# A change to a kernel

A Trainium2 kernel in raw Bass. Each change is traced through the code before it is run; then its result is given, and at the end why.

## The inputs

From the reference program:

~~~python
D_MODEL = 1024
BATCH = 1
SEQ = 512
DEPTH = 2
CHUNK = 64
N_EVEN = (DEPTH + 1) // 2
N_ODD = DEPTH // 2
D_MIX = D_MODEL
D_A = D_MIX // 2
A_HEADS = 8
A_HEAD_DIM = D_A // A_HEADS
A_CONV = 4
LRU_C = 8.0
D_B = D_MIX // 2
B_GROUPS = 8
B_GROUP_DIM = D_B // B_GROUPS
SGU_BLOCK = 128
N_HEADS = 16
HEAD_DIM = D_MODEL // N_HEADS
N_PREV_CHUNKS = 8
BAND = (N_PREV_CHUNKS + 1) * CHUNK
MAX_REL = 256
N_REL = 2 * MAX_REL + 1
D_FF = 2752
FFN_CONV = 3
EPS = 1e-6
NEG_INF = -1e30
kernel_name = "hybrid_rglru_sgu_bandattn_convffn"
~~~

The reference program's inputs, by name, type and shape:

~~~text
x: float32 [1, 512, 1024]
norm_ab: float32 [1, 1024]
w_in_ab: float32 [1, 1024, 2048]
lru_conv_w: float32 [1, 4, 512]
lru_conv_b: float32 [1, 512]
lru_gate_r_w: float32 [1, 8, 64, 64]
lru_gate_r_b: float32 [1, 512]
lru_gate_i_w: float32 [1, 8, 64, 64]
lru_gate_i_b: float32 [1, 512]
lru_lambda: float32 [1, 512]
sgu_ln_g: float32 [1, 512]
sgu_ln_b: float32 [1, 512]
sgu_w: float32 [1, 8, 128, 128]
sgu_b: float32 [1, 8, 128]
w_out_ab: float32 [1, 1024, 1024]
norm_attn: float32 [1, 1024]
w_qkv: float32 [1, 1024, 3072]
rel_bias: float32 [1, 16, 513]
w_o: float32 [1, 1024, 1024]
norm_ffn: float32 [2, 1024]
ffn_w_up: float32 [2, 1024, 5504]
ffn_conv_w: float32 [2, 3, 5504]
ffn_conv_b: float32 [2, 5504]
ffn_w_down: float32 [2, 2752, 1024]
norm_final: float32 [1024]
~~~

## The kernel

This version passes the check below. Parts that the changes do not touch are left out, as marked.

~~~python
from contextlib import ExitStack
import numpy as np
import concourse.bass as bass
from concourse import mybir
F32 = mybir.dt.float32
F32R = mybir.dt.float32r
ACT = mybir.ActivationFunctionType
ALU = mybir.AluOpType
P = 128
D = 1024
T = 512
KT = D // P
CHUNK = 64
HEADS, HD = 16, 64
PAIRS = HEADS // 2
# ... lines 16 to 26 left out
RAW = 6
RING = 3
UNIT = KT * P
# ... lines 30 to 43 left out
U_V = U_QKV
U_QK0 = U_V + 4
U_PAIR = U_QK0 + 2
U_LATE = U_PAIR + 3 * PAIRS - 3
U_WO = U_QKV + 3 * PAIRS
# ... lines 49 to 53 left out
TURNS = UNITS // RAW - 3
# ... lines 55 to 71 left out
ROOT_BANKS = [2, 5]
AG_BANKS = [3, 5, 0, 1]
SGU_BANKS = [4, 6, 7]
# ... lines 75 to 82 stand in the diff
CONV_BANKS = [3, 4]
# ... lines 84 to 99 stand in the diff
TURN_BANK = 4
# ... lines 101 to 107 stand in the diff
SCORE_GROUPS = [[(3, 0)], [(2, 0), (0, 384)], [(1, 0)]]
SCORE_STEPS = [(hh, i) for hh in range(2) for group in SCORE_GROUPS for i, _ in group]
P_OFF = [0, 128, 384, 768]
P_COLS = 1280
TR_GROUPS = [[(hh, i, j) for i, j in blocks] for hh in range(2)
# ... lines 113 to 115 left out
TR_EACH = len(TR_GROUPS)
# ... lines 117 to 119 left out
FIRST_UNROLLED, LAST_UNROLLED = 15 * RAW, 22 * RAW
# ... lines 121 to 130 left out
def trunk(nc, x_in, weights, params, rel_rev, ln_g, ln_b, sgu_b, gain_row, out):
    ctx = ExitStack()
    with ctx:
# ... lines 134 to 148 left out
        raw = persistent("raw", [P, RAW, UNIT], F32)
# ... lines 150 to 161 left out
        psums = small[:, 10:18]
# ... lines 163 to 211 left out
        with ExitStack() as phase:
            def att_mem(name, shape, dt):
                return phase.enter_context(nc.sbuf_tensor(name, shape, dt))
            vo = att_mem("vo", [P, PAIRS, 2, T], F32R)
# ... lines 216 to 225 left out
            p_sb = att_mem("p_sb", [P, 2, P_COLS], F32)
# ... lines 227 to 233 left out
        bank = [ctx.enter_context(nc.psum_tensor(f"bank{i}", [P, T], F32)) for i in range(8)]
# ... lines 235 to 237 left out
        raw_in = [sem(f"raw_in{i}") for i in range(RAW)]
# ... lines 239 to 266 left out
        v_mm, v_hi_done, v_lo_done, vw_mm, vw_out, wo_mm = (
            sem(n) for n in ("v_mm", "v_hi_done", "v_lo_done", "vw_mm", "vw_out", "wo_mm"))
        qkv_out, qk_hi, qk_lo, score_mm, score_out, exp_done, p_norm = (
            sem(n) for n in ("qkv_out", "qk_hi", "qk_lo", "score_mm", "score_out", "exp_done", "p_norm"))
        ptr_mm, ptr_hi, ptr_lo, av_mm, o_half, o_sum, o_hi, o_lo, rsum_inv = (
            sem(n) for n in ("ptr_mm", "ptr_hi", "ptr_lo", "av_mm", "o_half", "o_sum", "o_hi", "o_lo", "rsum_inv"))
# ... lines 273 to 278 left out
            return par[:, bass.ds(m + (C_GAIN + norm * KT), 1)] if not isinstance(m, int) \
                else par[:, C_GAIN + norm * KT + m:C_GAIN + norm * KT + m + 1]
        def lru_par(m, k):
# ... lines 282 to 307 stand in the diff
            return (TR_BANKS if c < PAIRS - 1 else LATE_TR_BANKS)[t]
        def vw_count(c, n):
            return 4 * c + [0, 2, 1, 3][n] + 1 if c < EARLY else 4 * EARLY + 2 * (c - EARLY) + n + 1
# ... lines 311 to 315 left out
        def transposed(buf, t):
            if t == TR_EACH - 1:
                return buf[:, :, 1024:1280]
            return buf[:, t // 2, 512 * (t % 2):512 * (t % 2) + 512]
        def transposed_bank(c, t):
            src = bank[tr_bank(c, t)][:]
            return src.rearrange("p (h n) -> p h n", h=2) if t == TR_EACH - 1 else src
# ... lines 323 to 332 left out
        def _(sp):
            def load_unit(c, turn=0):
                n = c + RAW * turn
                if c >= RAW or not isinstance(turn, int):
                    sp.wait_ge(w_lo, n - (RAW - 1))
                at = weights[n] if isinstance(n, int) else weights[bass.ds(n, 1)].rearrange("u p c -> (u p) c")
                sp.dma_start(raw[:, c % RAW, :], at).then_inc(raw_in[c % RAW], 16)
# ... lines 340 to 349 left out
            for c in range(U_BV[0], RAW):
                load_unit(c)
# ... lines 352 to 358 left out
            for c in range(RAW, 2 * RAW + 3):
                load_unit(c)
            sp.wait_ge(ext_done, 1)
            sp.dma_start(ext_d, ext[:]).then_inc(ext_out, 16)
            load_unit(2 * RAW + 3)
            sp.wait_ge(ext_out, 16)
            sp.dma_start(bias_d, bass.AP(ext_d.tensor, P - 1, [[EXT, HEADS], [-1, P], [1, T]])).then_inc(bias_out, 16)
            for c in range(2 * RAW + 4, 3 * RAW):
                load_unit(c)
# ... lines 368 to 374 left out
            def load_turned(c, hh):
                sp.wait_ge(p_stored[hh], 16 * c + 16)
                sp.wait_ge(av_mm, 2 * c)
                for b in range(4):
                    sp.dma_start(pt[32 * b:32 * b + 32, hh].rearrange("p (a n) -> p a n", a=4),
                                 bass.AP(p_d.tensor, hh * P * P_COLS + b * QUARTER,
                                         [[P_COLS, 32], [32 * P_COLS, 4], [1, QUARTER]])).then_inc(p_in[hh], 16)
            with sp.Fori(0, FIRST_UNROLLED // RAW - 3) as turn:
                for c in range(3 * RAW, 4 * RAW):
# ... lines 384 to 398 stand in the diff
                for c in range(3 * RAW, 4 * RAW):
                    load_unit(c, turn)
            sp.wait_ge(w_used, U_DOWN[1])
            sp.dma_start(gain_rows, bass.AP(gain_row.tensor, D // 2, [[0, P], [1, D // 2]])).then_inc(gain_in, 16)
            sp.wait_ge(blocks_done, MT_ROW)
            for c in range(RAW * (TURNS + 2), UNITS):
                load_unit(c)
                n = c - RAW * (TURNS + 2)
# ... lines 407 to 424 left out
        def _(pool):
# ... lines 426 to 430 left out
            def split_lo(c, turn=0):
                pool.wait_ge(w_hi, c + 1 + RAW * turn)
                low, high = (w[:, c % RING].rearrange("p k c -> p (k c)") for w in (wl, wh))
                nc.gpsimd.tensor_tensor(low[:, 0:FIRST], raw[:, c % RAW, 0:FIRST], high[:, 0:FIRST], ALU.subtract
                                        ).then_inc(w_half, 1)
                nc.gpsimd.tensor_tensor(low[:, FIRST:], raw[:, c % RAW, FIRST:], high[:, FIRST:],
                                        ALU.subtract).then_inc(w_lo, 1)
# ... lines 438 to 464 left out
            for c in range(4, 7):
                split_lo(c)
            conv_lo(0)
            conv_lo(1)
            split_lo(7)
            conv_lo(2)
            conv_lo(3)
            for c in range(8, 13):
                split_lo(c)
            v_split_lo(0)
            split_lo(13)
            v_split_lo(1)
            pool.wait_ge(raw_in[U_SGU % RAW], 16 * (U_SGU // RAW + 1))
            pool.wait_ge(w_lo, 14)
            pool.wait_ge(v_lo, 2)
            nc.gpsimd.memset(raw[CHUNK:P, U_SGU % RAW].rearrange("p (g i) -> p g i", g=GROUPS)[:, :, 0:CHUNK],
                             0.0).then_inc(sgu_masked, 1)
            pool.wait_ge(sgu_masked, 1)
            split_lo(14)
            split_lo(U_SGU)
            split_lo(16)
            y_split_lo(0)
            y_split_lo(1)
            split_lo(17)
            y_split_lo(2)
            y_split_lo(3)
            split_lo(18)
            y_split_lo(4)
            y_split_lo(5)
            split_lo(19)
            y_split_lo(6)
            y_split_lo(7)
            split_lo(20)
            assert U_OUT == 3 * RAW
            for c in range(U_OUT + 3, 4 * RAW):
                split_lo(c)
            with pool.Fori(1, FIRST_UNROLLED // RAW - 3) as turn:
                for c in range(3 * RAW, 4 * RAW):
                    split_lo(c, turn)
# ... lines 504 to 508 left out
            def q_split_lo(c):
                pool.wait_ge(qk_hi, 2 * c + 1)
                nc.gpsimd.tensor_tensor(ql[:], q_sb[:], qh[:], ALU.subtract).then_inc(ql_pool, 1)
# ... lines 512 to 525 stand in the diff
                    split_lo(c, turn)
            for c in range(RAW * (TURNS + 3), UNITS):
                split_lo(c)
        @block.scalar
        def _(act):
            def split_hi(c, turn=0):
                if c >= UNITS:
                    return
                act.wait_ge(raw_in[c % RAW], 16 * (c // RAW + 1) + 16 * turn)
                if c == U_SGU:
                    act.wait_ge(sgu_masked, 1)
                if c >= RING:
                    act.wait_ge(w_used, c - (RING - 1) + RAW * turn)
                nc.scalar.activation(wh[:, c % RING].rearrange("p k c -> p (k c)"), raw[:, c % RAW],
                                     ACT.Copy).then_inc(w_hi, 1)
# ... lines 541 to 556 left out
            def statistics(norm, table=None, unit=None):
# ... lines 558 to 562 left out
                if unit is not None:
                    split_hi(unit)
                act.wait_ge(spread_mm, 1)
                nc.scalar.activation(rstd[:], bank[STAT_BANK][:], ACT.Copy).then_inc(rstd_done, 1)
            def wide_statistics(norm, unit=None):
                act.wait_ge(x_acc, norm * KT + KT)
                nc.scalar.activation(acch, acc[:], ACT.Copy).then_inc(wide_hi, 1)
                if unit is not None:
                    split_hi(unit)
# ... lines 572 to 603 left out
            split_hi(4)
# ... lines 605 to 614 left out
            split_hi(6)
# ... lines 616 to 619 left out
            split_hi(7)
# ... lines 621 to 642 left out
            split_hi(8)
# ... lines 644 to 652 left out
            split_hi(9)
            for m in range(MT_A):
                nc.scalar.activation(decay[:, m], rec[:, m], ACT.Exp, scale=lru_rate[:, m:m + 1]).then_inc(decay_done, 1)
            split_hi(10)
# ... lines 657 to 664 left out
            split_hi(11)
# ... lines 666 to 674 left out
            split_hi(12)
# ... lines 676 to 692 left out
            split_hi(13)
# ... lines 694 to 698 left out
            split_hi(14)
            gelu_up(2)
            split_hi(U_SGU)
            gelu_up(3)
            gelu_gate(0)
            split_hi(16)
            split_y(0)
            gelu_gate(1)
            split_hi(17)
            for s in range(1, 5):
                split_y(s)
            split_hi(18)
            split_y(5)
            gelu_gate(2)
            split_hi(19)
# ... lines 714 to 716 left out
            split_hi(20)
            def residual_tiles(first_unit, stage):
                for m in range(KT):
                    split_hi(first_unit + m + 3)
# ... lines 721 to 723 left out
            def ffn(layer):
                base = U_UP[layer]
                def gate_up(j, turn):
                    split_hi(base + 2 * j + 3 + layer, turn)
                    if layer == 0:
                        split_hi(base + 2 * j + 4, turn)
                    act.wait_ge(conv_done[layer], 2 * j + 1 + RAW * turn)
                    nc.scalar.activation(cg[:], bank[CONV_BANKS[0]][:], ACT.Silu).then_inc(silu_done[layer], 1)
                    if layer:
                        split_hi(base + 2 * j + 5, turn)
# ... lines 734 to 740 left out
                if layer == 0:
                    split_hi(base + 2 * FF_PAIRS + 3)
# ... lines 743 to 748 left out
                def down(mm, turn):
                    for u in range(3):
                        split_hi(base + 3 * mm + u + 3, turn)
# ... lines 752 to 756 left out
                if layer == 0:
                    wide_statistics(stage + 1, U_V + 3)
                    preload(ACT.Exp)
                    split_hi(U_QK0)
# ... lines 761 to 763 left out
            def load_bias(c):
                if c >= 2:
                    act.wait_ge(score_out, 8 * (c - 1))
# ... lines 767 to 777 left out
            def split_second_v(n):
                act.wait_ge(vw_out, vw_count(EARLY - 1, n))
                nc.scalar.activation(v_part(1, n, 0), by_head(v_sum[:, n]), ACT.Copy).then_inc(v_hi_done, 1)
            def split_qk(c, which):
# ... lines 782 to 789 stand in the diff
                                         accum_out=psums[:, 4 * hh + i:4 * hh + i + 1]).then_inc(exp_done, 1)
            def split_transposed(c, t):
# ... lines 792 to 795 left out
            def half_o(c, hh):
                act.wait_ge(av_mm, 2 * c + hh + 1)
                half, other = slice(HD * hh, HD * hh + HD), slice(HD * (1 - hh), HD * (1 - hh) + HD)
                if hh == 0 and c >= 1:
                    act.wait_ge(o_lo, c)
                nc.scalar.activation(o_sb[half], bank[av_bank(c, hh)][other, :], ACT.Copy).then_inc(o_half, 1)
            def split_o(c):
                act.wait_ge(o_sum, 2 * c + 2)
                nc.scalar.activation(oh[:, c], o_sb[:], ACT.Copy).then_inc(o_hi, 1)
            def normalise(c, hh):
                act.wait_ge(rsum_inv, 2 * c + hh + 1)
                for h, i in SCORE_STEPS:
                    if h == hh:
                        blk = p_sb[:, hh, P_OFF[i]:P_OFF[i] + P * (i + 1)]
                        nc.scalar.activation(blk, blk, ACT.Copy, scale=psums[:, 4 * hh + i:4 * hh + i + 1]
                                             ).then_inc(p_norm, 1)
            def p_split_hi(c, hh):
                act.wait_ge(p_in[hh], 64 * c + 64)
                if c:
                    act.wait_ge(av_mm, 2 * c)
                for n in range(2):
# ... lines 817 to 850 stand in the diff
                split_hi(unit)
                for t in range(TR_EACH):
                    split_transposed(c, t)
                split_hi(unit + 1)
                half_o(c, 0)
# ... lines 856 to 861 stand in the diff
                split_first_v(n)
            split_hi(U_PAIR)
            split_qk(0, 0)
            split_hi(U_PAIR + 1)
            split_qk(0, 1)
            split_hi(U_PAIR + 2)
            for c in range(PAIRS - 1):
                attend(c)
            attend_last(PAIRS - 1)
            for m in range(KT):
# ... lines 872 to 875 left out
                if m in LATE_SPLITS:
                    split_hi(U_UP[1] - 1 + LATE_SPLITS[m])
            wide_statistics(3, U_UP[1] + 3)
            ffn(1)
            for c in range(U_ROWS + 3, UNITS):
                split_hi(c)
# ... lines 882 to 900 left out
        def _(dve):
# ... lines 902 to 908 left out
            ts = nc.vector.tensor_scalar
# ... lines 910 to 928 left out
            def statistics(norm):
# ... lines 930 to 934 left out
                link(ts(stat, var, 1.0 / D, None, ALU.mult))
# ... lines 936 to 956 left out
            def decay_rate():
                rate = bank[LAM_BANK][:, 0:4]
                dve.wait_ge(lam_series, 1)
                link(ts(rate, lru_rate, 0.0, None, ALU.max))
                link(stt(rate, num, 2.0, rate, ALU.mult, ALU.add))
                ts(lru_rate, rate, -8.0, None, ALU.mult).then_inc(rate_done, 1)
                ts(lru_rate2, rate, -16.0, None, ALU.mult).then_inc(rate_done, 1)
# ... lines 964 to 968 left out
            link(ts(lru_rate, lam, -1.0, None, ALU.mult))
            tt(ln_var, lam, lru_rate, ALU.max).then_inc(lam_abs, 1)
            dve.wait_ge(lam_exp, 1)
            link(ts(den, num, 2.0, None, ALU.add))
# ... lines 973 to 975 left out
            link(ts(series, ratio2, 1.0 / 17, None, ALU.mult))
# ... lines 977 to 1023 left out
            link(ts(ext[:, 0:EXT_CLIP], relt[:, 0:1].to_broadcast([HEADS, EXT_CLIP]), -1.0, None, ALU.mult))
            ts(ext[:, EXT_CLIP:EXT], relt[:, 0:EXT - EXT_CLIP], -1.0, None, ALU.mult).then_inc(ext_done, 1)
# ... lines 1026 to 1029 left out
            ts(ln_var, ln_mv[:, :, 1], EPS, None, ALU.add).then_inc(ln_var_done, 1)
# ... lines 1031 to 1041 left out
            link(ts(ln_tmp, ln_tmp, -0.5, 1.5, ALU.mult, ALU.add))
# ... lines 1043 to 1108 left out
            def residual_tiles(first_unit, stage):
                for m in range(KT):
                    dve.wait_ge(w_used, first_unit + m + 1)
# ... lines 1112 to 1114 left out
            def ffn(layer):
# ... lines 1116 to 1118 left out
                def conv(t, turn, u, c, at):
                    dve.wait_ge(w_used, base + t + 1 + RAW * turn)
                    tt(u[:, 2:], bank[UP_BANKS[t % 6]][:], rstd[:], ALU.mult).then_inc(up_free[layer], 1)
                    dve.wait_ge(up_free[layer], t + 1 + RAW * turn)
                    tap = [par[:, bass.ds(at + k, 1)] if not isinstance(at, int) else par[:, at + k:at + k + 1]
                           for k in range(4)]
                    link(ts(c[:], u[:, 2:2 + T], tap[2], tap[3], ALU.mult, ALU.add))
# ... lines 1126 to 1157 left out
                def down(mm, turn):
                    m = mm + 2 * turn
                    dve.wait_ge(w_used, base_d + 3 * mm + 3 + RAW * turn)
# ... lines 1161 to 1172 left out
            def qk_evacuate(c, which):
                dve.wait_ge(w_used, (unit_k if which else unit_q)(c) + 1)
                if c >= 1:
                    if which == 0 and c > 1:
                        dve.wait_ge(ql_pool, c - 1)
                    else:
                        dve.wait_ge(qk_lo, c + which)
                ps = bank[proj_bank(c, which)]
                if which == 0:
                    stt(q_sb[:], ps[:], -(HD ** -0.5), rstd[:], ALU.mult, ALU.mult).then_inc(qkv_out, 1)
                else:
                    tt(k_sb[:], ps[:], rstd[:], ALU.mult).then_inc(qkv_out, 1)
            def qk_split_lo(c, which):
                dve.wait_ge(qk_hi, 2 * c + which + 1)
                hi, lo = (kh, kl) if which else (qh, ql)
                tt(lo[:], (k_sb if which else q_sb)[:], hi[:], ALU.subtract).then_inc(qk_lo, 1)
# ... lines 1189 to 1192 left out
            def second_v_lo(n):
                dve.wait_ge(v_hi_done, 4 + n + 1)
                tt(v_part(1, n, 1), by_head(v_sum[:, n]), v_part(1, n, 0), ALU.subtract).then_inc(v_lo_done, 1)
            def vw_evacuate(c, n):
                if n < (3 if c < EARLY else 1):
                    dve.wait_ge(vw_mm, 3 * c + n + 1 if c < EARLY else 3 * EARLY + c - EARLY + 1)
                else:
                    dve.wait_ge(w_used, unit_vw(c) + 1)
                ps = bank[vw_bank(c, n)][:]
                if c >= EARLY:
                    m = 2 * (c - EARLY) + n
                    ins = tt(x[:, m], x[:, m], ps, ALU.add)
                elif c == 0:
                    ins = ts(v_sum[:, n], ps, rstd_col[:, n:n + 1], None, ALU.mult)
                else:
                    dve.wait_ge(vw_out, vw_count(c - 1, n))
                    ins = stt(v_sum[:, n], ps, rstd_col[:, n:n + 1], v_sum[:, n], ALU.mult, ALU.add)
                ins.then_inc(vw_out, 1)
            def scores(c, g, hh):
                if g == 0 and hh == 0:
                    dve.wait_ge(bias_in[c % 2], 16 * (c // 2 + 1))
                    if c:
                        dve.wait_ge(p_stored[1], 16 * c)
                dve.wait_ge(score_mm, 6 * c + 2 * g + hh + 1)
                nc.vector.memset(gate_word[:, 3 * hh + g:3 * hh + g + 1], 0.0)
                for i, col in SCORE_GROUPS[g]:
                    n = P * (i + 1)
                    nc.vector.tensor_tensor_reduce(
                        out=p_sb[:, hh, P_OFF[i]:P_OFF[i] + n],
                        in0=bank[score_bank(c, g, hh)][:, col:col + n], in1=bias[:, c % 2, hh, T - n:T],
                        scale=1.0, scalar=3.0e38, op0=ALU.add, op1=ALU.min,
                        accum_out=neg_min[:, 4 * hh + i:4 * hh + i + 1]).then_inc(score_out, 1)
            def inverse_sums(c, hh):
# ... lines 1226 to 1238 stand in the diff
                    dve.wait_ge(p_stored[hh], 16 * c)
                if hh:
                    dve.wait_ge(p_turned, 10 * (2 * c + hh))
                for i in range(4):
                    for j in range(i + 1):
                        at = 32 * (TURNED_AT[j] + i - j)
                        blk = p_sb[:, hh, P_OFF[i] + P * j:P_OFF[i] + P * j + P].rearrange("p (b c) -> p b c", b=4)
                        nc.vector.transpose(p_blocks[hh][:, :, at:at + 32], blk).then_inc(p_turned, 1)
            def transposed_split_lo(c, t):
                dve.wait_ge(ptr_hi, t + 1)
                tt(transposed(ptl, t), transposed_bank(c, t), transposed(pth, t), ALU.subtract).then_inc(ptr_lo, 1)
            def o_add(c, hh):
                dve.wait_ge(o_half, 2 * c + hh + 1)
                half = slice(HD * hh, HD * hh + HD)
                tt(o_sb[half], bank[av_bank(c, hh)][half, :], o_sb[half], ALU.add).then_inc(o_sum, 1)
            def o_split_lo(c):
# ... lines 1255 to 1308 stand in the diff
            for n in range(4):
                first_v_lo(n)
            for which in range(2):
                qk_evacuate(0, which)
                qk_split_lo(0, which)
            for c in range(PAIRS - 1):
                attend(c)
            attend_last(PAIRS - 1)
            def late_add(m):
                if m in LATE_ENDS:
                    dve.wait_ge(w_used, U_LATE + 1 + LATE_ENDS[m])
# ... lines 1320 to 1338 left out
            ts(part_eps, row_sums, 1.0 / D, EPS, ALU.mult, ALU.add).then_inc(part_done, 1)
            dve.wait_ge(part_done, 1)
            link(ts(part_half, part_eps, -0.5, None, ALU.mult))
# ... lines 1342 to 1379 left out
        def _(pe):
# ... lines 1381 to 1384 left out
            def tiles(dst, unit, ks, first, last, src=(None, None)):
                mh, ml = src
                slot = unit % RING
                for n, k in enumerate(ks):
# ... lines 1389 to 1391 left out
            def whole(unit, b, turn=0, src=None):
                pe.wait_ge(w_lo, unit + 1 + RAW * turn)
                tiles(bank[b][:], unit, range(KT), True, True, src or (xh, xl)).then_inc(w_used, 1)
            def first_units(unit, banks, norm):
                a, b = bank[banks[0]][:], bank[banks[1]][:]
# ... lines 1397 to 1492 left out
            def gate_items(items):
                slot = U_GATES % RING
                for item in items:
# ... lines 1496 to 1500 left out
                    elif g:
# ... lines 1502 to 1530 left out
            def mix_items(items):
                slot = U_SGU % RING
                for item in items:
# ... lines 1534 to 1538 left out
                    elif item < 3:
# ... lines 1540 to 1560 left out
            def residual_start(unit, banks, src, order, ready):
                for b in range(OUT_AHEAD):
                    pe.wait_ge(w_lo, unit + b + 1)
                    for n, k in enumerate(order[:-1]):
                        if b == 0:
                            ready(n)
                        tiles(bank[banks[b]][:], unit + b, [k], n == 0, False, src)
                ready(KT - 1)
                for b in range(OUT_AHEAD):
                    tiles(bank[banks[b]][:], unit + b, [order[-1]], False, True, src).then_inc(w_used, 1)
# ... lines 1571 to 1579 left out
            def ffn(layer):
# ... lines 1581 to 1597 left out
                def k_tile(dst, m, kt, cols, turn=0):
                    u, k = divmod(kt, KT)
                    slot = (base + 3 * m + u) % RING
                    if k == 0:
                        pe.wait_ge(w_lo, base + 3 * m + u + 1 + RAW * turn)
# ... lines 1603 to 1692 left out
            def project(c, which, ks=range(KT)):
                unit = (unit_k if which else unit_q)(c)
                if ks[0] == 0:
                    pe.wait_ge(w_lo, unit + 1)
                    if which == 0 and c == 1:
# ... lines 1698 to 1704 stand in the diff
                    ins.then_inc(w_used, 1)
# ... lines 1706 to 1712 stand in the diff
                slot = unit % RING
                pe.wait_ge(w_lo, unit + 1)
                for n in range(4):
                    vw_free(c, n)
# ... lines 1717 to 1729 left out
            def early_output(c, n):
                unit = unit_vw(c)
                if n == 0:
                    pe.wait_ge(w_lo, unit + 1)
                    pe.wait_ge(o_lo, EARLY)
                output_half(bank[vw_bank(c, n)][:], unit, n, 0, range(EARLY), True, True
                            ).then_inc(w_used if n else vw_mm, 1)
            def late_output(m, ks):
                for k in ks:
                    n = LATE_STEPS.index((m, k))
                    unit, at = U_LATE + 1 + n // KT, n % KT
                    if at == 0:
                        pe.wait_ge(w_half, unit + 1)
                    if at == FIRST // P:
                        pe.wait_ge(w_lo, unit + 1)
                    ins = product(bank[RES_BANKS[2][m]][:], wh[:, unit % RING, at], wl[:, unit % RING, at],
                                  oh[:, EARLY + k], ol[:, EARLY + k], k == 0, k == EARLY - 1)
                    if at == KT - 1:
                        ins.then_inc(w_used, 1)
                    elif k == EARLY - 1:
                        ins.then_inc(wo_mm, 1)
            def scores(c):
                pe.wait_ge(qk_lo, c + 2)
                if c == 0:
                    pe.wait_ge(v_lo_done, 4)
                for g in range(3):
                    if g < 2 and c >= 2:
# ... lines 1757 to 1763 stand in the diff
                            for hh in range(2):
                                rows = slice(HD * hh, HD * hh + HD)
                                ins = nc.tensor.matmul(bank[score_bank(c, g, hh)][:, col:col + keys],
                                                       q[rows, P * i:P * i + P], k[rows, 0:keys],
                                                       start=start, stop=stop)
                                if stop and n == len(SCORE_GROUPS[g]) - 1:
                                    ins.then_inc(score_mm, 1)
# ... lines 1771 to 1776 stand in the diff
                        ins = nc.tensor.transpose(bank[tr_bank(c, t)][:, P * n:P * n + P],
                                                  p_sb[:, hh, P_OFF[i] + P * j:P_OFF[i] + P * j + P], ident[:])
                    ins.then_inc(ptr_mm, 1)
            def weighted_v(c):
# ... lines 1781 to 1787 stand in the diff
                        for p in (pth, ptl):
                            at = slice(TURNED_AT[j], TURNED_AT[j] + 4 - j)
                            turned_p = p[:, hh].rearrange("p (a n t) -> p a n t", a=4, t=32)[:, :, at]
                            ins = nc.tensor.matmul(dst[:, :, j:4], v, turned_p, start=j == 0 and p is pth,
                                                   stop=j == 3 and p is ptl)
                    ins.then_inc(av_mm, 1)
# ... lines 1794 to 1801 stand in the diff
                        nc.tensor.matmul(bank[av_bank(c, hh)][:, P * j:T], v, pth[:, hh, at], start=j == 0, stop=False)
                        ins = nc.tensor.matmul(bank[av_bank(c, hh)][:, P * j:T], v, ptl[:, hh, at],
# ... lines 1804 to 1807 left out
            project(0, 0)
            project(0, 1)
            project(1, 0, range(Q_AHEAD))
            for c in range(PAIRS - 1):
                scores(c)
# ... lines 1813 to 1855 stand in the diff
            for m in range(6):
                late_output(m, range(LATE_READY, EARLY))
            late_output(6, range(EARLY))
            pe.wait_ge(x_ready, 2 * KT + 2)
            late_output(7, range(EARLY))
# ... lines 1861 to 1864 left out
def pack_weights(w_in, gate_r, gate_i, sgu_w, w_out, w_qkv, w_o, w_up, w_down):
# ... lines 1866 to 1868 left out
    for g, w in enumerate((gate_r, gate_i)):
# ... lines 1870 to 1875 left out
    parts = [a_x, b_v[0:2], gates, b_v[2:], b_u, a_g[0:2], sgu, a_g[2:], column_tiles(w_out)]
# ... lines 1877 to 1885 left out
    parts += up(w_up[0]) + [down(w_down[0])]
    w_q, w_k = (column_tiles(w_qkv[:, D * n:D * n + D]) for n in range(2))
# ... lines 1888 to 1890 left out
    o_late = np.stack([o_tiles[m, :, EARLY + k] for m, k in LATE_STEPS], 1)
    o_late = o_late.reshape(P, 4, UNIT).transpose(1, 0, 2)
# ... lines 1893 to 1901 stand in the diff
    return np.concatenate([p.reshape(-1, P, UNIT) for p in parts], 0)
def pack_params(norms, conv_w, conv_b, lru_conv_w, lru_conv_b, r_b, i_b, lam):
# ... lines 1904 to 1942 left out
~~~

## The check

Each version is built for the chip and then run in the instruction-level simulator with its race detector on. The run must end, and the outputs must be finite and agree with the reference within bounds. A version can fail by a data race, a semaphore race, a deadlock, NaN or inf, wrong values, a read of memory that it has not written, or a refusal by the build. The simulator fills memory that was never written with NaN and refuses most reads of bytes that still belong to an earlier tile.

## Change 1, to the kernel above

~~~diff
--- before.py
+++ after.py
@@ -75,8 +75,8 @@
 OUT_AHEAD = 2
 WO_AHEAD = 5
 LATE_READY = PAIRS // 2 - 1
-LATE_STEPS = [(0, 0), (0, 1), (1, 0), (1, 1), (0, 2), (1, 2)]
-LATE_STEPS += [(m, k) for m in range(2, 6) for k in range(PAIRS // 2 - 1)] + [(m, PAIRS // 2 - 1) for m in range(6)]
+LATE_ORDER = [2, 3, 0, 1, 4, 5]
+LATE_STEPS = [(m, k) for m in LATE_ORDER for k in range(PAIRS // 2 - 1)] + [(m, PAIRS // 2 - 1) for m in range(6)]
 LATE_STEPS += [(m, k) for m in range(6, 8) for k in range(PAIRS // 2)]
 LATE_ENDS = {LATE_STEPS[n][0]: n // KT + 1 for n in range(KT - 1, 4 * KT, KT) if LATE_STEPS[n][1] == PAIRS // 2 - 1}
 UP_BANKS = [0, 1, 2, 5, 6, 7]
@@ -84,16 +84,16 @@
 ATT_PROJ_BANKS = [0, 1]
 SCORE_BANKS = [[2, 3], [4, 5], [6, 7]]
 Q_AHEAD = 5
+AV_AFTER_K = (4, 5)
 EARLY = PAIRS // 2
 V_BANKS = [0, 2, 5, 6]
 LATE_AV_BANKS = [6, 3]
 LATE_SQUARE_BANK = 6
 LATE_SPLITS = {1: 2, 4: 3}
 LATE_SCORE_BANKS = [[2, 0], [4, 5], [6, 7]]
-LATE_TR_BANKS = [2, 0, 4, 5, 6]
+LATE_TR_BANKS = [2, 0, 4, 3, 6]
 FIRST_QK_BANKS = [1, 3]
 SPARE_BANKS = [7, 6, 3]
-EARLY_BANKS = [3, 7]
 ROW_BANKS = [0, 1, 2, 5]
 PART_BANK = 6
 SCALE_BANK = 3
@@ -101,7 +101,10 @@
 TT = T // P
 ROW_SPLIT = 16
 AV_BANKS = [2, 4]
-LAST_AV_BANKS = [7, 3]
+EARLY_AV_BANKS = [6, 5]
+LAST_AV_BANKS = [7, 5]
+EARLY_BANKS = [2, 4]
+LAST_EARLY_BANKS = [1, 3, 1, 7]
 RES_BANKS = [[6, 2] + [3, 4] * 3, [3, 4] * 4, [1, 7, 2, 0, 4, 5, 3, 7], [3, 4] * 4]
 Y_ORDER = [0, 1, 4, 5, 6, 7, 2, 3]
 SGU_FILL = [range(0, 3), range(3, 6), range(6, KT)]
@@ -282,26 +285,29 @@
             return par[:, C_LRU + 8 * m + k:C_LRU + 8 * m + k + 1]
         def tile_of(buf, m):
             return buf[:, m] if isinstance(m, int) else buf[:, bass.ds(m, 1), :]
+        def first_unit(c):
+            return U_PAIR + 3 * c - (c > EARLY)
+        def split_unit(c):
+            return U_PAIR + 3 * c + 3 - (c > EARLY)
         def unit_q(c):
-            return U_PAIR + 3 * (c - 1) if c else U_QK0
+            return first_unit(c - 1) if c else U_QK0
         def unit_k(c):
-            if c == EARLY + 1:
-                return U_PAIR + 3 * EARLY + 1
-            return U_PAIR + 3 * (c - 1) + 2 if c else U_QK0 + 1
+            return first_unit(c - 1) + 2 - (c == EARLY + 1) if c else U_QK0 + 1
         def unit_vw(c):
-            if c == EARLY:
-                return U_PAIR + 3 * EARLY + 2
-            return U_PAIR + 3 * c + 1 if c < PAIRS - 1 else U_LATE
+            if c >= PAIRS - 2:
+                return first_unit(PAIRS - 1) + c - PAIRS + 2
+            return first_unit(c + (c >= EARLY)) + 1
         def proj_bank(c, which):
             if c == 0:
                 return FIRST_QK_BANKS[which]
-            return ATT_PROJ_BANKS[(c - 1) % 2]
+            return ATT_PROJ_BANKS[which if c == EARLY + 1 else (c - 1) % 2]
         def vw_bank(c, n):
-            if c == PAIRS - 1:
-                return [1, 3][n]
-            return [ATT_PROJ_BANKS[(c + 1) % 2] if c < EARLY else SPARE_BANKS[2], *SPARE_BANKS][n]
+            if c >= EARLY:
+                return EARLY_BANKS[n] if c < PAIRS - 2 else LAST_EARLY_BANKS[2 * (c - PAIRS + 2) + n]
+            return [ATT_PROJ_BANKS[(c + 1) % 2], *SPARE_BANKS][n]
         def av_bank(c, hh):
-            return (AV_BANKS if c < PAIRS - 2 else LAST_AV_BANKS if c == PAIRS - 2 else LATE_AV_BANKS)[hh]
+            banks = AV_BANKS if c < EARLY else EARLY_AV_BANKS if c < PAIRS - 2 else LAST_AV_BANKS
+            return (banks if c < PAIRS - 1 else LATE_AV_BANKS)[hh]
         def score_bank(c, g, hh):
             return (SCORE_BANKS if c < PAIRS - 1 else LATE_SCORE_BANKS)[g][hh]
         def tr_bank(c, t):
@@ -384,15 +390,13 @@
                     load_unit(c, turn)
             n = FIRST_UNROLLED
             for c in range(PAIRS - 1):
-                while n < U_PAIR + 3 * c + 9:
+                while n < first_unit(c + 1) + RAW:
                     load_unit(n)
                     n += 1
                 store_blocks(c, 0)
                 store_blocks(c, 1)
-                for hh in range(2):
-                    load_unit(n + hh)
-                    load_turned(c, hh)
-                n += 2
+                load_turned(c, 0)
+                load_turned(c, 1)
             for c in range(n, LAST_UNROLLED):
                 load_unit(c)
             with sp.Fori(LAST_UNROLLED // RAW - 3, TURNS - 1) as turn:
@@ -512,14 +516,17 @@
             for c in range(FIRST_UNROLLED, U_PAIR + 3):
                 split_lo(c)
             for c in range(PAIRS - 1):
-                unit = U_PAIR + 3 * (c + 1)
+                unit = split_unit(c)
                 q_split_lo(c + 1)
                 split_lo(unit)
                 split_lo(unit + 1)
                 p_split_lo(c, 0)
-                split_lo(unit + 2)
+                if c != EARLY and c != PAIRS - 2:
+                    split_lo(unit + 2)
                 p_split_lo(c, 1)
-            for c in range(U_PAIR + 3 * PAIRS, LAST_UNROLLED):
+                if c == PAIRS - 2:
+                    split_lo(unit + 2)
+            for c in range(first_unit(PAIRS), LAST_UNROLLED):
                 split_lo(c)
             with pool.Fori(LAST_UNROLLED // RAW - 3, TURNS) as turn:
                 for c in range(3 * RAW, 4 * RAW):
@@ -782,8 +789,8 @@
                 act.wait_ge(qkv_out, 2 * c + which + 1)
                 nc.scalar.activation((kh if which else qh)[:], (k_sb if which else q_sb)[:],
                                      ACT.Copy).then_inc(qk_hi, 1)
-            def exponentials(c):
-                for n, (hh, i) in enumerate(SCORE_STEPS):
+            def exponentials(c, hh):
+                for n, i in ((n, i) for n, (h, i) in enumerate(SCORE_STEPS) if h == hh):
                     act.wait_ge(score_out, 8 * c + n + 1)
                     blk = p_sb[:, hh, P_OFF[i]:P_OFF[i] + P * (i + 1)]
                     nc.scalar.activation(blk, blk, ACT.Exp, scale=-1.0, bias=neg_min[:, 4 * hh + i:4 * hh + i + 1],
@@ -817,34 +824,40 @@
                     at = slice(2 * QUARTER * n, 2 * QUARTER * n + 2 * QUARTER)
                     nc.scalar.activation(pth[:, hh, at], pt[:, hh, at], ACT.Copy).then_inc(p_hi, 1)
             def attend(c):
-                unit = U_PAIR + 3 * (c + 1)
+                unit = split_unit(c)
                 load_bias(c + 1)
-                exponentials(c)
+                exponentials(c, 0)
                 normalise(c, 0)
+                exponentials(c, 1)
                 normalise(c, 1)
                 split_qk(c + 1, 0)
                 split_hi(unit)
-                if c == EARLY:
+                if c in AV_AFTER_K:
+                    split_hi(unit + 1)
+                    if c == EARLY:
+                        for n in range(4):
+                            split_second_v(n)
                     split_qk(c + 1, 1)
                 if c:
                     half_o(c - 1, 0)
                     half_o(c - 1, 1)
-                if c == EARLY:
+                if c not in AV_AFTER_K:
+                    split_hi(unit + 1)
+                if c:
                     split_o(c - 1)
-                split_hi(unit + 1)
-                if c and c != EARLY:
-                    split_o(c - 1)
-                if c == EARLY:
-                    for n in range(4):
-                        split_second_v(n)
-                if c != EARLY:
+                if c not in AV_AFTER_K:
                     split_qk(c + 1, 1)
                 p_split_hi(c, 0)
-                split_hi(unit + 2)
+                if c != EARLY and c != PAIRS - 2:
+                    split_hi(unit + 2)
                 p_split_hi(c, 1)
+                if c == PAIRS - 2:
+                    split_hi(unit + 2)
             def attend_last(c):
-                unit = U_PAIR + 3 * (c + 1)
-                exponentials(c)
+                unit = split_unit(c)
+                for hh in range(2):
+                    exponentials(c, hh)
+                    normalise(c, hh)
                 half_o(c - 1, 0)
                 half_o(c - 1, 1)
                 split_o(c - 1)
@@ -856,6 +869,7 @@
                 half_o(c, 1)
                 split_o(c)
                 split_hi(unit + 2)
+                split_hi(unit + 3)
             load_bias(0)
             split_hi(U_QK0 + 1)
             for n in range(4):
@@ -1226,13 +1240,6 @@
                 dve.wait_ge(exp_done, 8 * c + 4 * hh + 4)
                 r = psums[:, 4 * hh:4 * hh + 4]
                 nc.vector.reciprocal(r, r).then_inc(rsum_inv, 1)
-            def normalise(c, hh):
-                inverse_sums(c, hh)
-                dve.wait_ge(rsum_inv, 2 * c + hh + 1)
-                for h, i in SCORE_STEPS:
-                    if h == hh:
-                        blk = p_sb[:, hh, P_OFF[i]:P_OFF[i] + P * (i + 1)]
-                        ts(blk, blk, psums[:, 4 * hh + i:4 * hh + i + 1], None, ALU.mult).then_inc(p_norm, 1)
             def turn_p(c, hh):
                 dve.wait_ge(p_norm, 8 * c + 4 * hh + 4)
                 if c:
@@ -1255,54 +1262,64 @@
                 dve.wait_ge(o_hi, c + 1)
                 tt(ol[:, c], o_sb[:], oh[:, c], ALU.subtract).then_inc(o_lo, 1)
             def all_scores(c):
-                for hh in range(2):
-                    for g in range(3):
-                        scores(c, g, hh)
+                for g in range(3):
+                    scores(c, g, 0)
+                scores(c, 0, 1)
+                inverse_sums(c, 0)
+                scores(c, 1, 1)
+                scores(c, 2, 1)
             def attend(c):
                 all_scores(c)
                 qk_evacuate(c + 1, 0)
-                inverse_sums(c, 0)
+                inverse_sums(c, 1)
                 if c < EARLY:
                     vw_evacuate(c, 0)
-                inverse_sums(c, 1)
+                if c == EARLY + 1:
+                    second_v_lo(2)
+                    second_v_lo(3)
+                turn_p(c, 0)
                 if c == EARLY:
                     qk_evacuate(c + 1, 1)
-                turn_p(c, 0)
                 turn_p(c, 1)
                 if c < EARLY:
                     vw_evacuate(c, 2)
                     vw_evacuate(c, 1)
                     vw_evacuate(c, 3)
                 elif c > EARLY:
-                    vw_evacuate(c, 0)
-                    vw_evacuate(c, 1)
-                if c == EARLY:
+                    vw_evacuate(c - 1, 0)
+                    vw_evacuate(c - 1, 1)
+                if c in AV_AFTER_K:
+                    if c == EARLY:
+                        second_v_lo(0)
+                        second_v_lo(1)
+                    else:
+                        qk_evacuate(c + 1, 1)
                     qk_split_lo(c + 1, 1)
                 if c:
                     o_add(c - 1, 0)
                     o_add(c - 1, 1)
-                if c != EARLY:
+                if c not in AV_AFTER_K:
                     qk_evacuate(c + 1, 1)
-                if c:
+                if c and c != PAIRS - 2:
                     o_split_lo(c - 1)
-                if c == EARLY:
-                    for n in range(4):
-                        second_v_lo(n)
-                    vw_evacuate(c, 0)
-                    vw_evacuate(c, 1)
-                else:
+                if c not in AV_AFTER_K:
                     qk_split_lo(c + 1, 1)
+                if c == PAIRS - 2:
+                    o_split_lo(c - 1)
             def attend_last(c):
-                vw_evacuate(c, 0)
+                vw_evacuate(PAIRS - 2, 0)
                 all_scores(c)
-                vw_evacuate(c, 1)
-                normalise(c, 0)
-                normalise(c, 1)
+                inverse_sums(c, 1)
+                vw_evacuate(PAIRS - 2, 1)
                 o_add(c - 1, 0)
                 o_add(c - 1, 1)
                 o_split_lo(c - 1)
-                for t in range(TR_EACH):
+                for t in range(3):
                     transposed_split_lo(c, t)
+                vw_evacuate(PAIRS - 1, 0)
+                for t in range(3, TR_EACH):
+                    transposed_split_lo(c, t)
+                vw_evacuate(PAIRS - 1, 1)
                 o_add(c, 0)
                 o_add(c, 1)
                 o_split_lo(c)
@@ -1698,7 +1715,9 @@
                         pe.wait_ge(v_lo_done, 1)
                     elif which == 0 and c > 1:
                         pe.wait_ge(vw_out, vw_count(min(c - 2, EARLY - 1), 0))
-                    elif c:
+                        if c == EARLY + 2:
+                            pe.wait_ge(qkv_out, 2 * c)
+                    elif c and c != EARLY + 1:
                         pe.wait_ge(qkv_out, 2 * c + 1)
                 ins = tiles(bank[proj_bank(c, which)][:], unit, ks, ks[0] == 0, ks[-1] == KT - 1, (xh, xl))
                 if ks[-1] == KT - 1:
@@ -1706,7 +1725,7 @@
             def vw_free(c, n):
                 if n == 0:
                     pe.wait_ge(qkv_out, 2 * c + 2)
-                if n or c >= EARLY:
+                if n:
                     pe.wait_ge(score_out, 8 * c + 8)
             def second_v(c):
                 unit = unit_vw(c)
@@ -1757,7 +1776,7 @@
                         pe.wait_ge(o_sum, 2 * c - 3 + g)
                     if g == 0 and c >= 1:
                         pe.wait_ge(ql_pool, c)
-                        pe.wait_ge(vw_out, 4 * c if c <= EARLY else 4 * EARLY + 2 * (c - EARLY))
+                        pe.wait_ge(vw_out, 4 * c if c <= EARLY else 4 * EARLY + 2 * (c - EARLY - 1))
                     for n, (i, col) in enumerate(SCORE_GROUPS[g]):
                         keys = P * (i + 1)
                         for q, k, start, stop in ((qh, kh, True, False), (qh, kl, False, False), (ql, kh, False, True)):
@@ -1771,6 +1790,8 @@
             def transpose_p(c):
                 pe.wait_ge(score_out, 8 * c + 8)
                 for t, blocks in enumerate(TR_GROUPS):
+                    if t == 3:
+                        pe.wait_ge(vw_out, vw_count(c - 1, 1))
                     if t in (0, 2):
                         pe.wait_ge(p_norm, 8 * c + 2 * t + 4)
                     for n, (hh, i, j) in enumerate(blocks):
@@ -1781,7 +1802,7 @@
                 pe.wait_ge(v_lo_done, 4 if c < EARLY else 8)
                 pe.wait_ge(p_lo, 4 * c + 4)
                 for hh in range(2):
-                    pe.wait_ge(score_out, 8 * c + 9 + 2 * hh if c < PAIRS - 2 else 8 * c + 16)
+                    pe.wait_ge(score_out, 8 * c + 9 + 2 * hh if c < EARLY else 8 * c + 16)
                     dst = bank[av_bank(c, hh)][:].rearrange("p (i a t) -> p a i t", i=4, a=4)
                     for j in range(4):
                         v = vo[:, c, hh, P * j:P * j + P]
@@ -1794,8 +1815,6 @@
             def weighted_v_last(c):
                 pe.wait_ge(ptr_lo, TR_EACH)
                 for hh in range(2):
-                    if hh:
-                        pe.wait_ge(vw_out, vw_count(c, 1))
                     for j in range(4):
                         v = vo[:, c, hh, P * j:P * j + P]
                         at = slice(KEY_OFF[j], KEY_OFF[j] + T - P * j)
@@ -1813,43 +1832,40 @@
                 project(c + 1, 0, range(Q_AHEAD, KT))
                 if c < EARLY:
                     second_v(c)
-                if c > EARLY:
+                elif c > EARLY:
                     for n in range(2):
-                        vw_free(c, n)
-                        early_output(c, n)
-                if c and c != EARLY:
+                        pe.wait_ge(score_out, 8 * c + 1 + 2 * n)
+                        early_output(c - 1, n)
+                if c in AV_AFTER_K:
+                    project(c + 1, 1)
                     weighted_v(c - 1)
-                project(c + 1, 1)
-                if c == EARLY:
-                    weighted_v(c - 1)
+                else:
+                    project(c + 1, 1, range(KT // 2))
+                    if c:
+                        weighted_v(c - 1)
+                    project(c + 1, 1, range(KT // 2, KT))
                 if c < PAIRS - 2:
                     project(c + 2, 0, range(Q_AHEAD))
-                    if c == EARLY:
-                        for n in range(2):
-                            vw_free(c, n)
-                            early_output(c, n)
-                else:
-                    pe.wait_ge(vw_out, vw_count(c, 0))
-                    early_output(c + 1, 0)
             c, ready = PAIRS - 1, range(LATE_READY)
+            early_output(c - 1, 0)
             scores(c)
-            early_output(c, 1)
-            pe.wait_ge(o_lo, c - 1)
-            pe.wait_ge(vw_out, vw_count(c, 0))
-            late_output(0, range(2))
-            pe.wait_ge(vw_out, vw_count(c, 1))
+            early_output(c - 1, 1)
+            pe.wait_ge(vw_out, vw_count(c - 1, 0))
+            early_output(c, 0)
             weighted_v(c - 1)
             transpose_p(c)
-            pe.wait_ge(o_sum, 2 * c)
-            late_output(1, range(2))
+            pe.wait_ge(o_sum, 2 * c - 1)
+            early_output(c, 1)
             pe.wait_ge(o_lo, c)
-            late_output(0, range(2, 3))
-            late_output(1, range(2, 3))
             pe.wait_ge(ptr_lo, 1)
             late_output(2, ready)
             pe.wait_ge(ptr_lo, 2)
             late_output(3, ready)
             weighted_v_last(c)
+            pe.wait_ge(vw_out, vw_count(c, 0))
+            late_output(0, ready)
+            pe.wait_ge(vw_out, vw_count(c, 1))
+            late_output(1, ready)
             late_output(4, ready)
             late_output(5, ready)
             pe.wait_ge(o_lo, PAIRS)
@@ -1893,9 +1909,10 @@
     between = list(v_units[1]) + list(o_early)
     parts += [v_units[0], w_q[0:1], w_k[0:1]]
     for c in range(PAIRS - 1):
-        second, third = between[c][None], w_k[c + 1:c + 2]
-        parts += [w_q[c + 1:c + 2]] + ([third, second] if c == EARLY else [second, third])
-    parts += [between[PAIRS - 1][None], o_late]
+        parts += [w_q[c + 1:c + 2], w_k[c + 1:c + 2]]
+        if c != EARLY:
+            parts.insert(-1, between[c - (c > EARLY)][None])
+    parts += [o[None] for o in between[PAIRS - 2:]] + [o_late]
     ff_rows = np.concatenate([w_down[1], w_down[1][FF_PAIRS * P:]], 0)[:, D // 2:]
     parts += up(w_up[1]) + [down(w_down[1])[0:3 * MT_ROW]]
     parts += [ff_rows.reshape(FF_KT // 2, 2, P, D // 2).transpose(0, 2, 1, 3)]
~~~

### Trace

1. The hunks in order.
   - Constants: `LATE_STEPS` is reordered, and `AV_AFTER_K`, `EARLY_AV_BANKS`, `EARLY_BANKS`, `LAST_EARLY_BANKS`, `LAST_AV_BANKS` and `LATE_TR_BANKS` are set.
   - Index helpers: units and banks of q, k, vw and av.
   - SP: load schedule. Pool: split schedule.
   - ACT: exponentials per half, split order, `attend_last` normalising on ACT.
   - DVE: `normalise` removed, `inverse_sums` moved inside `all_scores`, early outputs shifted by one pair.
   - PE: waits in `project`, `vw_free`, `scores`, `transpose_p`, `weighted_v`; main order.
   - Packing: order of `between`.

2. Do the packed units match the indices? Counting from U_PAIR, `first_unit(0..8)` = 0, 3, 6, 9, 12, 14, 17, 20, 23. Packing gives q, between, k for c=0..3 (0..11), q5 and k5 at 12 and 13, then q6, between[4], k6 at 14..16, q7, between[5], k7 at 17..19, between[6] and [7] at 20 and 21, and `o_late` from 22. `unit_q(5..7)` = 12, 14, 17; `unit_k(5..7)` = 13, 16, 19; `unit_vw(4..7)` = 15, 18, 20, 21. U_LATE is 21, so late units start at 22. `parts.insert(-1, ...)` lands between q and k. All agree.

3. Splits. `split_unit` for c=0..7 is 3, 6, 9, 12, 15, 17, 20, 23. ACT and Pool skip the third unit only at c=4 (15, 16); c=6 does 20, 21, 22, with 22 after `p_split` (6,1). The ACT tail does 23..26; Pool resumes at `first_unit(PAIRS)` = 23. No unit is skipped or doubled.

4. Is `w_used` raised in unit order? PE uses 12, 13 (c=4), 14, 15, 16 (c=5), 17, 18, 19 (c=6), then 20, 21 through `early_output(6,1)` and `(7,1)`, then 22 on. `LATE_STEPS` goes m=2, 3, 0, 1, 4, 5 with k 0..2, then k=3 for m 0..5, then m 6 and 7: the calls keep that order. `LATE_ENDS` comes out {5: 3, 7: 4}: step 23 is (5,3), closing unit 24, and `late_add(5)` waits for 25 relative. The order holds.

5. Does the ring stall? `split_hi(n)` waits w_used n-2. c=4: 16 waits for 14, met by `project(5,1)`, which comes before `weighted_v(3)`. c=5: 18 waits for 16, met by `early_output(4,1)`. c=6: 21 waits for 19, met by `early_output(5,1)`; 22 waits for 20, met by `project(7,1)`. Tail: 24 waits for 22, `early_output(7,1)`, issued before `weighted_v_last`; 25 waits for 23, reached at step 7, (0,1); 26 waits for 24, reached at (5,0). None needs a unit split behind it.

6. SP loads. At c the loads go below `first_unit(c+1) + RAW`: 9, 12, 15, 18, 20, 23, 26. `load_unit(n)` needs unit n-6 split by Pool. At c=4, 19 needs 13 (Pool trip 3). At c=6, 25 needs 19 (Pool trip 5, after `p_split_lo(5,0)`, whose turned data SP already issued). Each trip splits at most up to 22 at c=6, already loaded. No cycle through `load_turned`, which needs av_mm 2c from `weighted_v(c-1)` in the same PE trip.

7. Can the reciprocal inside `all_scores` block? `inverse_sums(c, 0)` waits exp_done 8c+4. ACT runs `exponentials(c, 0)`, whose last wait is score_out 8c+4, satisfied by the three hh=0 groups, since `SCORE_STEPS` gives 1+2+1 increments. `load_bias(c+1)` waits only score_out 8c. ACT then waits rsum_inv 2c+1, just supplied, and takes `exponentials(c, 1)`, which needs the two remaining score groups; DVE is free to issue them. Columns 0..3 and 4..7 of `psums` are disjoint. `normalise(c, 0)` reading ACT's own exponentials is ordered through exp_done and the reciprocal's rsum_inv.

8. Projection banks. k5 goes to bank 1, q5 to bank 0, without the qkv_out wait. Bank 1's last owner is k4; `scores(4)` waits qk_lo 6, produced after k4's evacuation. q6 reuses bank 1 after `pe.wait_ge(qkv_out, 2 * c)` = 12, which is k5's evacuation. q7 in bank 0 follows `project(6,1)`'s wait of 13, past q5's 11. k5 evacuation sits between the two `turn_p` calls and needs w_used 14 only, so no loop. Splitting `project(c+1, 1)` round `weighted_v(c-1)` keeps one start and one stop, in a bank other than the AV banks.

9. Early outputs in banks 2 and 4. `early_output(c-1, n)` waits score_out 8c+1+2n: group 0 hh=0 is bank 2 (first increment), group 1 hh=0 is bank 4 (third). They are evacuated at vw_out 17, 18 (c=5) and 19, 20 (c=6). `scores(6)` waits 18, `scores(7)` waits 20. For c=4, 5 the AV banks are 6 and 5: `weighted_v` waits score_out 8c+16, the whole next pair. Are groups with bank 6 safe later, as group 2 has no o_sum wait? Group 1 waits o_sum 2c-2, which at c=6 is 10 and covers both halves of pair 4, and group 2 follows on PE; at c=7 it is 12. Closed.

10. Second V. `split_second_v` runs at ACT c=4 after `split_hi` of 16; DVE takes lows 0, 1 in c=4 and 2, 3 in c=5 before `turn_p`. `weighted_v(4)` waits v_lo_done 8. Its predecessor on PE, `project(6,1)`, needs qkv_out 13, evacuated earlier on DVE. No cycle.

11. Tail banks.
    - `early_output(6,0)` writes bank 1; k6 left at qkv_out 14 and PE has waited 15.
    - `(6,1)` writes bank 3; pair 6's score there was read before the qk_lo 9 that `scores(7)` waits on.
    - `(7,0)` writes bank 1 after vw_out 21.
    - `weighted_v(6)` writes 7 and 5 after score_out 64.
    - `transpose_p` writes 2, 0, 4, then 3 after vw_out 22, then 6.
    - `(7,1)` writes bank 7 after o_sum 13, which is `o_add(6,0)`; that follows `half_o(6,0)`.

12. Tail continued. `weighted_v_last` writes 6 and 3 after all five ptr_lo, covering transposes t=4 and t=3; the removed vw_out wait guarded bank 3 when the early output lived there. `late_output` m=2, 3 wait ptr_lo 1, 2 for banks 2, 0; m=0 waits vw_out 23 for bank 1; m=1 waits 24 for bank 7; m=4 uses bank 4 after ptr_lo 5; m=5 uses bank 5 after o_lo 7, which follows both `o_add(6)`. Operands `oh`/`ol` of pairs 4..6 are covered by o_lo 7. The Trainium skill (PSUM page) asks that two engines be kept apart by bank and quadrant; these waits do that.

13. Tail progress. DVE: `vw_evacuate(6,0)`, scores, `(6,1)`, `o_add(6)`, splits t 0..2, `(7,0)`, splits, `(7,1)`. PE reaches `weighted_v(6)` on vw_out 21 and transpose 3 on vw_out 22, both ahead of `o_add`. ACT normalises both halves before `half_o(6,0)`, so p_norm 64 arrives; counts 8c+4 and 8c+8 match. `half_o(6,0)` needs o_lo 6, given by `o_split_lo(5)`, which now follows `qk_split_lo(7,1)`; ACT's `split_qk(7,1)` comes after `split_o(5)`, needing only o_sum 12. No ring of waits. `split_transposed` is partly left out, but its overwrite of `pth` follows `half_o(6,1)`, hence av_mm 14.

14. Same-engine adds into x: `late_add` reads columns that `vw_evacuate(7,n)` wrote; between them DVE's `o_split_lo(7)` waits on ACT's o_hi, which waits on later DVE o_sum increments, so the writes are complete.

15. No fault is found. The riskiest new access is transpose t=3 in bank 3, closed by `pe.wait_ge(vw_out, vw_count(c - 1, 1))`; next is q6 in bank 1, closed by the new qkv_out wait. The forecast is a pass, with left-out lines (store_blocks, late additions) as the remaining doubt.

Verdict before the run: it passes the check (chance of passing: 83 in 100).

### Result

The version passed the check.

## Why change 1 passed

A near version failed with a data race:

~~~text
PsumBankConflict: PSUM bank conflict (core 0): Activation READ(bank5) and the earlier PE WRITE(bank5) both use PSUM bank 5, partitions 0-31, and nothing orders them: the earlier instruction is PE instruction #3191 and engine Activation is only synchronized with PE instructions through #3175.
Prior Instruction I-6440 :  PE Matmult out=[dt.float32@bank5_set+384:[[512, 128], [1, 128]]] in=[dt.float32@ident_set:[[128, 128], [1, 128]], dt.float32@p_sb_set+2432:[[2560, 128], [1, 128]]] start_tensor_calc=True stop_tensor_calc=True is_transpose=True tile_size=(128, 128) tile_position=(0, 0)  update:S[ptr_mm]++1
[cut]
~~~

From that version to this one (the hunks that bear on the fault; 10 others are left out):

~~~diff
--- before.py
+++ after.py
@@ -92,5 +92,5 @@
 LATE_SPLITS = {1: 2, 4: 3}
 LATE_SCORE_BANKS = [[2, 0], [4, 5], [6, 7]]
-LATE_TR_BANKS = [2, 0, 4, 5, 6]
+LATE_TR_BANKS = [2, 0, 4, 3, 6]
 FIRST_QK_BANKS = [1, 3]
 SPARE_BANKS = [7, 6, 3]
~~~

The most fragile place is PSUM bank 5 in the tail. `LAST_AV_BANKS = [7, 5]` puts the second half of pair 6's weighted values there, and ACT reads it in `half_o(c - 1, 1)`. PE issues `weighted_v(c - 1)` and goes straight into `transpose_p(c)`. Its waits (score_out 64, p_norm 60 and 64, vw_out 22) name no event after that read.

`LATE_TR_BANKS = [2, 0, 4, 3, 6]` keeps bank 5 out of the transposes. Bank 5 is next written by `late_output(5, ready)`, behind `pe.wait_ge(o_lo, c)` with c = 7, which follows both `o_add(6, ...)`. The new occupant, bank 3, is guarded by `pe.wait_ge(vw_out, vw_count(c - 1, 1))`, 22.

The near version had 5 as fourth entry. The message shows a PE transpose writing bank 5 at column 384, and an ACT read ordered with PE only through #3175. Four groups of four transposes make #3191 the sixteenth after #3175, so #3175 is likely the last matmul of `weighted_v(6)` and the read likely `half_o(6, 1)`; the message does not name it.

The rule, that two engines on one bank and quadrant must be ordered, comes from the message and from the Trainium skill's PSUM page. In the kernel before the change bank 5 also held transposes, but `LAST_AV_BANKS = [7, 3]` kept pair 6 away from it.

On a chip. No chip run of this version is shown, and a pass in the simulator leaves that open.

The trace in hindsight. The forecast was right. Steps 11 and 12 decided it: they place the AV halves in 7 and 5, the transposes in 2, 0, 4, 3 and 6, and reopen bank 5 only after o_lo 7.

Step 8 has one false claim, "needs w_used 14 only": `qk_evacuate(5, 1)` also runs `dve.wait_ge(qk_lo, c + which)`, 6. DVE itself supplied that with k4, so the no-loop finding stands.

Step 7's "waits only" for `load_bias`, step 13's `split_transposed` and step 14's `late_add` rest partly on left-out lines. The pass settles step 15's doubt about left-out lines for the simulator.

To carry over. When a tail reassigns PSUM banks, list for each bank the last reader on another engine and check that the next PE writer waits on something that follows that read; a wait for another bank's evacuation that does not itself follow the read does not cover it.
